# A change to a kernel

A Trainium2 kernel in raw Bass. Each change is traced through the code before it is run; then its result is given, and at the end why.

## The inputs

From the reference program:

~~~python
D_MODEL = 1024
BATCH = 1
SEQ = 1024
DEPTH = 1
HEAD_DIM = 64
BLOCK = 128
WINDOW = 128
A_Q_HEADS = 8
A_KV_HEADS = 2
A_GROUP = A_Q_HEADS // A_KV_HEADS
B_HEADS = 8
N_BRANCHES = 2
ROPE_THETA = 10000.0
RMS_EPS = 1e-6
_ffn_raw = (8 * D_MODEL + 2) // 3
D_FF = ((_ffn_raw + 255) // 256) * 256
A_Q_W = A_Q_HEADS * HEAD_DIM
A_KV_W = A_KV_HEADS * HEAD_DIM
B_W = B_HEADS * HEAD_DIM
GATE_W = N_BRANCHES * D_MODEL
IN_SPLITS = [A_Q_W, A_KV_W, A_KV_W, B_W, B_W, B_W, B_HEADS, GATE_W]
IN_OFFSETS = list(np.cumsum(IN_SPLITS)[:-1])
IN_W = int(sum(IN_SPLITS))
N_ADA = 6
kernel_name = "hybrid_swa_sink_fox_gated_block"
_drawn_inputs = setup_inputs
def setup_inputs(seed: int = 0) -> dict:
    key = jax.random.key(seed)
    ks = jax.random.split(key, 20)
    f32 = jnp.float32
    nrm = lambda k, shape, s: jax.random.normal(k, shape, f32) * s
    x = nrm(ks[0], (BATCH, SEQ, D_MODEL), 1.0)
    c = nrm(ks[1], (BATCH, D_MODEL), 1.0)
    positions = jnp.broadcast_to(jnp.arange(SEQ, dtype=jnp.int32), (BATCH, SEQ))
    w_ada = nrm(ks[2], (DEPTH, D_MODEL, N_ADA * D_MODEL), 0.5 * D_MODEL ** -0.5)
    b_ada = nrm(ks[3], (DEPTH, N_ADA * D_MODEL), 0.01)
    g_pre_mix = 1.0 + nrm(ks[4], (DEPTH, D_MODEL), 0.05)
    g_post_mix = 1.0 + nrm(ks[5], (DEPTH, D_MODEL), 0.05)
    w_in = nrm(ks[6], (DEPTH, D_MODEL, IN_W), D_MODEL ** -0.5)
    b_f = 1.0 + nrm(ks[7], (DEPTH, B_HEADS), 0.1)
    sinks = nrm(ks[8], (DEPTH, A_Q_HEADS), 0.5)
    w_branch_a = nrm(ks[9], (DEPTH, A_Q_W, D_MODEL), A_Q_W ** -0.5)
    w_branch_b = nrm(ks[10], (DEPTH, B_W, D_MODEL), B_W ** -0.5)
    w_out = nrm(ks[11], (DEPTH, D_MODEL, D_MODEL), D_MODEL ** -0.5)
    g_pre_ffn = 1.0 + nrm(ks[12], (DEPTH, D_MODEL), 0.05)
    g_post_ffn = 1.0 + nrm(ks[13], (DEPTH, D_MODEL), 0.05)
    w_ffn_in = nrm(ks[14], (DEPTH, D_MODEL, 2 * D_FF), D_MODEL ** -0.5)
    w_ffn_out = nrm(ks[15], (DEPTH, D_FF, D_MODEL), D_FF ** -0.5)
    return {"x": x, "c": c, "positions": positions, "w_ada": w_ada, "b_ada": b_ada,
            "g_pre_mix": g_pre_mix, "g_post_mix": g_post_mix, "w_in": w_in, "b_f": b_f,
            "sinks": sinks, "w_branch_a": w_branch_a, "w_branch_b": w_branch_b,
            "w_out": w_out, "g_pre_ffn": g_pre_ffn, "g_post_ffn": g_post_ffn,
            "w_ffn_in": w_ffn_in, "w_ffn_out": w_ffn_out}
def setup_inputs(seed=0):
    import zlib
    import numpy as np
    out = dict(_drawn_inputs(seed))
    spreads = {}
    factors = {'b_ada': 3.299, 'b_f': 4.09, 'sinks': 8.0, 'g_post_ffn': 2.702}
    for name, (base, spread) in spreads.items():
        noise = np.random.default_rng([zlib.crc32(name.encode()), seed]).standard_normal(out[name].shape)
        drawn = base * np.exp(spread * noise) if base else spread * noise
        out[name] = __import__('jax').numpy.asarray(drawn.astype(out[name].dtype))
    for name, factor in factors.items():
        out[name] = (out[name] * factor).astype(out[name].dtype)
    return out
~~~

## The kernel

This version passes the check below. Parts that the changes do not touch are left out, as marked.

~~~python
from contextlib import ExitStack
import math
import concourse.bass as bass
from concourse import mybir
F32 = mybir.dt.float32
F32R = mybir.dt.float32r
BF16 = mybir.dt.bfloat16
I32 = mybir.dt.int32
ALU = mybir.AluOpType
ACT = mybir.ActivationFunctionType
P = 128
HALF = 64
NT = 512
# ... lines 14 to 21 left out
def hybrid_layer(nc, x, c, positions, w_ada, b_ada, g_pre_mix, g_post_mix, w_in, b_f, sinks,
                 w_branch_a, w_branch_b, w_out, g_pre_ffn, g_post_ffn, w_ffn_in, w_ffn_out,
                 inv_freq, out):
    S, D = x.shape[1], x.shape[2]
    NTOK = S // P
    KD = D // P
    CH = S // NT
    FT = w_ffn_out.shape[1] // P
    DFF = FT * P
# ... lines 31 to 35 left out
    C_QB = C_VA + A_KV * HD
    C_KB = C_QB + B_H * HD
# ... lines 38 to 44 left out
    VA_AT = F_AT + B_H
    SM = 1.0 / math.sqrt(HD)
    assert (S, D, HD, VB_W, A_Q, B_H) == (1024, 1024, 64, 512, 8, 8)
# ... lines 48 to 53 stand in the diff
    def at(name, off, shape, dt=F32):
        return nc.alloc_sbuf_tensor_at(name, shape, dt, offset=base + off)
    cursor = [0]
# ... lines 57 to 94 left out
    P_END = (cursor[0] + 63) // 64 * 64
    H0 = P_END
    W0 = H0 + 64 * KB
# ... lines 98 to 137 left out
    ncum = at("ncum", R0 + 106 * KB, [B_H, S])
    oa_raw = at("oa_raw", R0 + 40 * KB, [P, 4, S])
    oa_hl = [at("oa_hi", R0 + 56 * KB, [P, 4, S], F32R), at("oa_lo", R0 + 40 * KB, [P, 4, S], F32R)]
    ob_raw = at("ob_raw", R0 + 16 * KB, [P, 4, S])
    ob_hl = [at("ob_hi", R0, [P, 4, S], F32R), at("ob_lo", R0 + 16 * KB, [P, 4, S], F32R)]
    merged = at("merged", R0 + 72 * KB, [P, KD, S])
# ... lines 144 to 147 left out
    grow = at("grow", R0 + CS, [P, 2, D])
    woraw = at("woraw", R0 + CS + 8 * KB, [P, 2, D])
    wo_at = [R0 + (40 + 8 * k) * KB for k in range(4)] + [R0 + 8 * k * KB for k in range(4)]
    wo_hl = [[at(f"wo_{s}{k}", o + 4 * i * KB, [P, D], F32R) for i, s in enumerate(("hi", "lo"))]
             for k, o in enumerate(wo_at)]
    xr = at("xr", R0 + CS + 8 * KB, [P, 2, D])
    x1 = at("x1", R0 + 72 * KB, [P, 2, D])
    xn = at("xn", R0 + 80 * KB, [P, 4, D])
    htmp2 = at("htmp2", R0 + 96 * KB, [P, 2, NT])
    junk2 = at("junk2", R0 + 100 * KB, [P, D])
    junk_x = at("junk_x", R0 + CS - 8 * KB, [P, D])
    diag = at("diag", R0 + 36 * KB, [P, 4, P])
    KH = KD // 2
    h_new = [at(f"h_new{k}", R0 + (64 + 2 * k) * KB, [P, NT]) for k in range(KD)]
    h_old = [at(f"h_old{k}", R0 + (96 + 2 * k if k < KH else 72 + 2 * k) * KB, [P, NT]) for k in range(KD)]
    T_AT = {"T1": (h_old, 0), "T3": (h_new, 0), "T2": (h_new, KH), "T4": (h_old, KH)}
    t_hl = {name: [at(f"{name}_{s}", R0 + (16 * n + 8 * i) * KB, [P, KH, NT], F32R) for i, s in enumerate(("hi", "lo"))]
# ... lines 165 to 167 left out
    ws_hl = [[at(f"ws_{s}{i}", R0 + (o + 2 * h) * KB, [P, KH, P], F32R) for h, s in enumerate(("hi", "lo"))]
             for i, o in enumerate(ws_at)]
    s_tmp = [at(f"s_tmp{i}", R0 + CS + (8 + 2 * i) * KB, [P, KH, P]) for i in range(4)]
    p1c, p5c, u_sum = [at(name, W0 + (8 + 2 * i) * KB, [P, NT]) for i, name in enumerate(("p1c", "p5c", "u_sum"))]
# ... lines 172 to 178 stand in the diff
    b_keep = [at(f"b_keep{j}", keep_at[2 * j + 1], [P, NT]) for j in range(KF)]
    s_keep = [at(f"s_keep{j}", R0 + (40 + 2 * j) * KB, [P, NT]) for j in range(KF)]
    dn_raw = [at(f"dn_raw{r}", H0 + (32 * (r // 4) + 4 * (r % 4)) * KB, [P, NT]) for r in range(RING)]
    dn_at = [W0 + 16 * KB, R0 + 88 * KB, W0] + [R0 + 8 * n * KB for n in range(RING - 3)]
    da_hl = [[at(f"da_{h}{n}", o + 2 * i * KB, [P, NT], F32R) for i, h in enumerate(("hi", "lo"))] for n, o in enumerate(dn_at)]
    db_hl = [[at(f"db_{h}{n}", o + (4 + 2 * i) * KB, [P, NT], F32R) for i, h in enumerate(("hi", "lo"))]
             for n, o in enumerate(dn_at)]
    c11, c22, usum, c12 = [[at(f"{name}_{tt}", H0 + (o + 2 * tt) * KB, [P, NT]) for tt in range(4)]
                           for name, o in (("c11", 16), ("c22", 24), ("usum", 48), ("c12", 56))]
    x1r = at("x1r", R0 + 40 * KB, [P, 4, D])
    fin = at("fin", R0 + 80 * KB, [P, 2, D])
    junk3 = at("junk3", W0 + 14 * KB, [P, NT])
    A_T, B_P = 2 * NTOK, 4
# ... lines 192 to 238 left out
    N_PROJ = len(chunks)
# ... lines 240 to 274 left out
    for pb in range(B_P):
        first = 14 + 4 * pb if pb < B_P - 1 else N_PROJ
        for nth, counts in enumerate(PAIR_FILL):
            gap = step0(pb) + PAIR_EVAC[pb == B_P - 1][nth]
            made = 0
            for k, count in counts.items():
                mm_at[step0(pb) + k].append((first + nth, made, made + count))
                made += count
            assert made == 3 * KD
            evac_at[gap].append(first + nth)
            fills[first + nth] = (list(counts), gap)
# ... lines 286 to 298 left out
    N_FF = N_ATT + N_BR
# ... lines 300 to 304 left out
    PLAIN = 2
    NW = FT - PLAIN
    T_ORDER = [(name, k) for name in T_AT for k in range(KH)]
    T_LO = {name: KH * (n + 1) for n, name in enumerate(T_AT)}
    WS_FREE = (T_LO["T3"], T_LO["T3"], T_LO["T2"], T_LO["T2"], T_LO["T4"], T_LO["T4"], T_LO["T1"])
    PRODUCTS = ("P1", "P5", "P6", "P3", "P7", "P2", "P4")
# ... lines 311 to 313 left out
    def t_fp32(name, k):
        tiles, first = T_AT[name]
        return tiles[first + k]
# ... lines 317 to 352 stand in the diff
            return (a_keep if what == "A11" else b_keep)[j][:, :]
        return dn_raw[raw_no[m, what] % RING][:, :]
    def dn_left(m):
        name, j = dn_step_of(m)
        if name in ("P5", "P6", "P3"):
# ... lines 358 to 367 stand in the diff
        return KF * (p + 1) + 5 + tt
    evacs = {}
# ... lines 370 to 384 left out
    with ExitStack() as ctx:
        PS = ctx.enter_context(nc.psum_tensor("PS", [P, 8, NT], F32))
        def sem(name):
            return ctx.enter_context(nc.semaphore(name))
# ... lines 389 to 392 left out
        tile_in = [sem(f"tile_in{k}") for k in range(KD)]
# ... lines 394 to 429 left out
        ff_ready, silu_ok, ff_ok = sem("ff_ready"), sem("silu_ok"), sem("ff_ok")
        t_old, t_sum, t_hi, t_lo = sem("t_old"), sem("t_sum"), sem("t_hi"), sem("t_lo")
        raw_in = [sem("raw_in0"), sem("raw_in1")]
# ... lines 433 to 439 stand in the diff
        done = [sem("done0"), sem("done1")]
        block = ctx.enter_context(nc.Block())
# ... lines 442 to 447 left out
        w_fo_v = w_ffn_out[0].rearrange("(k p) n -> p k n", p=P)
# ... lines 449 to 452 left out
        def _(sp):
# ... lines 454 to 460 left out
            for k in range(KD):
                sp.dma_start(wvraw[:, k, 0:VB_W + B_H], w_in_v[:, k, C_VB:C_VB + VB_W + B_H]).then_inc(tile_in[k], 16)
                sp.dma_start(wvraw[:, k, VB_W + B_H:WV], w_in_v[:, k, C_VA:C_VA + VA_W]).then_inc(tile_in[k], 16)
# ... lines 464 to 467 left out
            def load_unit(n):
# ... lines 469 to 472 left out
                elif n < 5:
                    for f, col in enumerate((C_QA + UNIT_PAIR[n] * HD, C_QA + (UNIT_PAIR[n] + 4) * HD)):
                        sp.dma_start(wraw[:, n % 2, :, f * HD:(f + 1) * HD],
                                     w_in_v[:, :, col:col + HD]).then_inc(w_in_s[n % 2], 16 + 16 * f)
                else:
                    col = (C_KB, C_QB)[(n - 5) % 2] + (n - 5) // 2 * P
                    sp.dma_start(wraw[:, n % 2], w_in_v[:, :, col:col + P]).then_inc(w_in_s[n % 2], UNIT)
# ... lines 480 to 497 left out
            def load_gate_unit(n):
                q, r = divmod(n - N_ATT, 3)
                slot, col = n % 2, (q % 4) * 2 * P
# ... lines 501 to 504 left out
                elif q < 4:
                    for f in range(2):
                        sp.dma_start(wraw[f * HD:(f + 1) * HD, slot].rearrange("p (g m) n -> p g (m n)", m=2),
                                     w_a_v[f, :, :, col:col + 2 * P]).then_inc(w_in_s[slot], 16 + 16 * f)
# ... lines 509 to 558 left out
            for n in (N_FF, N_FF + 1):
                sp.wait_ge(w_split, n - 1)
                col = (n - N_FF) * DFF
                sp.dma_start(wraw[:, n % 2], w_fi_v[:, :, col:col + P]).then_inc(w_in_s[n % 2], UNIT)
# ... lines 563 to 572 left out
            def load_raw(par, tile_at):
                for j in range(2):
                    sp.dma_start(raw[par][:, j], w_fi_v[:, :, bass.ds(tile_at + j * DFF, P)]).then_inc(raw_in[par], 16)
            def store_ff(f_at, par, made):
                sp.wait_ge(ff_ok, made)
                sp.dma_start(ff_dram[bass.ds(f_at, 1)].rearrange("a p n -> p (a n)"),
# ... lines 579 to 582 left out
                sp.dma_start(wraw[:, n % 2], w_fi_v[:, :, j * DFF + P:j * DFF + 2 * P]).then_inc(w_in_s[n % 2], UNIT)
            sp.wait_ge(xt_ready, 4 * KD)
            load_raw(0, PLAIN * P)
# ... lines 586 to 596 stand in the diff
                    sp.wait_ge(fin_ok, 2 * t + hb + 1)
                    sp.dma_start(out_v[t][:, cols], fin[:, t % 2, cols]).then_inc(done[t % 2], 16)
            def consumed(m, what):
# ... lines 600 to 621 stand in the diff
                else:
# ... lines 623 to 635 stand in the diff
                    for i in range(2):
                        sp.wait_ge(x1_out[i], 16 * (NTOK // 2))
                    for t in range(4):
# ... lines 639 to 647 left out
        def _(pool):
# ... lines 649 to 670 left out
            for k in range(KD):
# ... lines 672 to 674 left out
                pool.tensor_tensor(wv_hl[1][:, k], wvraw[:, k], wv_hl[0][:, k].bitcast(F32), ALU.subtract)\
# ... lines 676 to 695 left out
            def split_outputs(f, raw, hl, loaded, hi_ok, split):
                pool.wait_ge(loaded, 16 * 4)
                pool.tensor_copy(hl[0][:, f], raw[:, f]).then_inc(hi_ok, 1)
                pool.wait_ge(hi_ok, f + 1)
                pool.tensor_tensor(hl[1][:, f], raw[:, f], hl[0][:, f].bitcast(F32), ALU.subtract).then_inc(split, 1)
            def rope_chunk(j):
# ... lines 702 to 708 left out
                pool.tensor_tensor(lo, a[:, :], hi.bitcast(F32), ALU.subtract).then_inc(rope_done, 1)
# ... lines 710 to 739 left out
            for n in range(16, N_FF):
                split_att(n)
                if n in (17, 20, 23, 25):
                    split_outputs((17, 20, 23, 25).index(n), ob_raw, ob_hl, ob_in, ob_hi_ok, ob_split)
                if n in (28, 31, 34, 36):
                    k = (28, 31, 34, 36).index(n)
                    pool.wait_ge(wo_hi_ok, k + 1)
                    pool.tensor_tensor(wo_hl[k][1][:, :], woraw[:, k % 2], wo_hl[k][0][:, :].bitcast(F32), ALU.subtract)\
# ... lines 748 to 751 left out
            for g in range(2 * KD, 4 * KD):
# ... lines 753 to 756 left out
                pool.tensor_tensor(act_hl[1][:, k, cols], tmp, act_hl[0][:, k, cols].bitcast(F32), ALU.subtract)\
                    .then_inc(h_lo, 1)
            def t_lo_part(q):
                name, k = T_ORDER[q]
                pool.wait_ge(t_hi, q + 1)
                pool.tensor_tensor(t_hl[name][1][:, k], t_fp32(name, k)[:, :], t_hl[name][0][:, k].bitcast(F32), ALU.subtract)\
                    .then_inc(t_lo, 1)
            def ws_lo_part(it, par, i):
                pool.wait_ge(fs_hi, it * (2 * NPR) + (NPR * par + i + 1))
                pool.tensor_tensor(ws_hl[i][1][:, :, :], left(par, i), ws_hl[i][0][:, :, :].bitcast(F32), ALU.subtract)\
                    .then_inc(fs_lo, 1)
            def split_plain(j):
                n = N_FF + 2 + j
                pool.wait_ge(w_hi_ok, n + 1)
                pool.tensor_tensor(w_hl[1][:, n % 2], wraw[:, n % 2], w_hl[0][:, n % 2].bitcast(F32), ALU.subtract)\
# ... lines 772 to 780 left out
            for i in range(4):
                ws_lo_part(0, 0, i)
            for q in range(12, 16):
# ... lines 784 to 803 stand in the diff
                act.wait_ge(x_in[half], 64)
                for t in range(4 * half, 4 * half + 4):
                    nc.scalar.activation(junk[:, :], xin[:, t], ACT.Square, accum_out=ssq[:, t:t + 1]).then_inc(ssq_ok, 1)
# ... lines 807 to 829 left out
            for src in (c, b_ada, g_pre_mix, g_post_mix, g_pre_ffn, g_post_ffn):
                n = src.shape[1] // P
                act.dma_start(prow[at_row:at_row + n, :], src[0].rearrange("(r p) -> r p", p=P)).then_inc(par_in, 16)
# ... lines 833 to 837 left out
            def wv_hi_part(k):
                act.wait_ge(tile_in[k], 32)
# ... lines 840 to 1008 left out
            def silu_plain(ff, ch):
                act.wait_ge(ff_ready, (1, 3, 5, 6)[2 * ff + ch])
# ... lines 1011 to 1039 left out
            def unit_hi(j):
                n = N_FF + 2 + j
                act.wait_ge(w_in_s[n % 2], UNIT * (n // 2 + 1))
                act.wait_ge(ff_ready, 3 + j)
# ... lines 1044 to 1066 left out
            with act.Fori(0, NW // 2 - 1) as it:
                for par in range(2):
                    act_pair(it, par, True)
            act_pair(NW // 2 - 1, 0, True)
            def loaded(m, what):
                q = load_no[m, what]
                act.wait_ge(tile_in[q % RING], 32 + 16 * (q // RING + 1))
            def down_hi(m):
                name, j = dn_step_of(m)
                n = m % RING
# ... lines 1077 to 1092 stand in the diff
                src = ((c11, c12) if t < 4 else (usum, c22))[hb][t % 4]
                if hb == 1:
                    act.wait_ge(dn_ev, ev_no[3 if t < 4 else 4, t % 4])
# ... lines 1096 to 1101 left out
                nc.scalar.activation(junk3[:, :], src[:, :], ACT.Square, accum_out=ssq_z[:, 2 * t + hb:2 * t + hb + 1])\
                    .then_inc(z_sq, 1)
            for m in range(3, DN):
                down_hi(m)
                if m in evacs and evacs[m][0] < 2:
                    p, tt = evacs[m]
                    act.wait_ge(dn_step, KF * (p + 1))
                    nc.scalar.activation((c11, c22)[p][tt][:, :], PS[:, dn_bank(p, tt)], ACT.Copy).then_inc(dn_copied, 1)
                if DN - KF <= m < DN - KF + NTOK:
                    z_square(m - DN + KF)
# ... lines 1112 to 1116 left out
        def _(dve):
# ... lines 1118 to 1123 left out
            def norm_var(half):
                cols = slice(4 * half, 4 * half + 4)
                dve.wait_ge(ssq_ok, 4 * half + 4)
                nc.vector.tensor_scalar(var[:, cols], ssq[:, cols], 1.0 / D, EPS, ALU.mult, ALU.add).then_inc(var_ok, 1)
# ... lines 1128 to 1160 left out
            def h_lo_part(g, scale, shift, tmp):
                k, half = g % KD, g // KD % 2
                dve.wait_ge(h_hi, g + 1)
                nc.vector.tensor_scalar(tmp[:, g % 2], act_hl[0][:, k, half * NT:(half + 1) * NT].bitcast(F32), shift[:, k:k + 1],
                                        None, ALU.subtract).then_inc(h_tmp, 1)
                dve.wait_ge(h_tmp, g + 1)
                cols = slice(half * NT, (half + 1) * NT)
                nc.vector.scalar_tensor_tensor(out=act_hl[1][:, k, cols], in0=PS[:, h_bank(g)], scalar=scale[:, k:k + 1],
                                               in1=tmp[:, g % 2], op0=ALU.mult, op1=ALU.subtract).then_inc(h_lo, 1)
            def v_lo_part(t):
# ... lines 1171 to 1176 left out
                nc.vector.tensor_tensor(vb_hl[:, t, 5:B_H, 1, :], PS[:, va_bank(t), 0:F_AT].rearrange("p (h d) -> p h d", d=HD),
                                        vb_hl[:, t, 5:B_H, 0, :].bitcast(F32), ALU.subtract).then_inc(v_taken, 1)
                dve.wait_ge(v_hi_ok, 2 * t + 2)
                nc.vector.tensor_tensor(vb_hl[:, t, 0:5, 1, :], PS[:, 5 + t % 2, 0:VB_1].rearrange("p (h d) -> p h d", d=HD),
                                        vb_hl[:, t, 0:5, 0, :].bitcast(F32), ALU.subtract).then_inc(v_taken, 1)
# ... lines 1182 to 1229 left out
            def score_stat(r):
                is_a, a, i = score_parts(r)
                src = banks(r)
# ... lines 1233 to 1272 left out
            def group_lo(gp):
                n = group_cols(gp)
                dve.wait_ge(grp_hi, gp + 1)
                nc.vector.tensor_tensor(pt_hl[gp % 3][1][:, 0:n], PS[:, 4 + gp % 2, 0:n],
                                        pt_hl[gp % 3][0][:, 0:n].bitcast(F32), ALU.subtract).then_inc(grp_lo, 1)
# ... lines 1278 to 1324 left out
            for gp in range(FIRST, NG + 1):
# ... lines 1326 to 1335 left out
                for j in evac_at[gp]:
# ... lines 1337 to 1340 left out
                    elif j < N_PROJ:
                        dve.wait_ge(proj_hi, j - N_ROPE + 1)
                        hi, lo = chunk_dst(j)
                        nc.vector.tensor_tensor(lo, PS[:, chunk_bank(j)], hi.bitcast(F32), ALU.subtract).then_inc(proj_taken, 1)
# ... lines 1345 to 1369 left out
            def merged_lo(k, half):
                cols = slice(half * NT, (half + 1) * NT)
                dve.wait_ge(m_hi_ok, half * KD + k + 1)
                nc.vector.tensor_tensor(act_hl[1][:, k, cols], merged[:, k, cols], act_hl[0][:, k, cols].bitcast(F32),
                                        ALU.subtract).then_inc(m_split, 1)
# ... lines 1375 to 1411 left out
            def residual(t):
                b = y_bank(t)
                dve.wait_ge(y_sq, t + 1)
                nc.vector.tensor_scalar(var[:, 8 + t:9 + t], ssq[:, 8 + t:9 + t], 1.0 / D, EPS, ALU.mult, ALU.add).then_inc(y_var, 1)
# ... lines 1416 to 1428 left out
            def x1_norm(t):
                dve.wait_ge(x1_sq, t + 1)
                nc.vector.tensor_scalar(var[:, 16 + t:17 + t], ssq[:, 16 + t:17 + t], 1.0 / D, EPS, ALU.mult, ALU.add).then_inc(x1_var, 1)
# ... lines 1432 to 1450 left out
            for kind, t in MIX_ORDER:
# ... lines 1452 to 1455 left out
                else:
                    if t == 1:
                        dve.wait_ge(h_lo, 3 * KD)
                        for k in range(KH):
# ... lines 1460 to 1462 left out
            def t_part(q):
                name, k = T_ORDER[q]
                out_t, in0, in1 = {"T1": (h_old[k], h_new[k], h_old[k]),
                                   "T3": (h_new[k], h_new[KH + k], h_new[k]),
                                   "T2": (h_new[KH + k], h_new[KH + k], h_old[k]),
                                   "T4": (h_old[KH + k], h_old[KH + k], h_new[KH + k])}[name]
                if name == "T1":
                    dve.wait_ge(t_old, k + 1)
                    dve.wait_ge(h_tmp, 3 * KD + k + 1)
                elif name == "T3":
                    dve.wait_ge(h_tmp, 3 * KD + KH + k + 1)
                    dve.wait_ge(h_lo, 3 * KD + k + 1)
                elif name == "T2":
                    dve.wait_ge(h_lo, 3 * KD + KH + k + 1)
                    dve.wait_ge(t_sum, KH + k + 1)
                else:
                    dve.wait_ge(t_old, KH + k + 1)
                    dve.wait_ge(t_sum, 2 * KH + k + 1)
                nc.vector.tensor_tensor(out_t[:, :], in0[:, :], in1[:, :], ALU.subtract).then_inc(t_sum, 1)
            def mult_plain(ff, ch):
                dve.wait_ge(silu_ok, 2 * ff + ch + 1)
                dve.wait_ge(ff_ready, (2, 4, 7, 8)[2 * ff + ch])
                nc.vector.tensor_tensor(sl[:, 2 * ff + ch], PS[:, 4 * (1 - ff) + 2 + ch], sl[:, 2 * ff + ch], ALU.mult)\
                    .then_inc(ff_ok, 1)
            def s_part(it, par, i, reuse):
                g, u = [[raw[par][:, j, KH * h:KH * h + KH] for h in range(2)] for j in range(2)]
                in0, in1, op = ((u[0], u[1], ALU.add), (s_tmp[0][:, :, :], g[0], ALU.subtract), (g[1], s_tmp[1][:, :, :], ALU.subtract),
                                (g[0], u[0], ALU.subtract))[i - 1]
                if i == 1:
                    dve.wait_ge(raw_in[par], it * 32 + 32)
                if reuse:
                    dve.wait_ge(fs_lo, it * (2 * NPR) + (NPR * (par - 1) + i + 1))
# ... lines 1495 to 1503 stand in the diff
                    dve.wait_ge(fs_g, it * (2 * SUMS) + (SUMS * par + c))
                dve.wait_ge(fs_copied, it * 4 + (2 * par + 1))
                nc.vector.tensor_tensor(u_sum[:, :], made(2), p1c[:, :], ALU.add).then_inc(fs_g, 1)
                dve.wait_ge(ff_out[par], it * 16 + 16)
                summed(1)
                nc.vector.tensor_tensor(gate[1], made(3), u_sum[:, :], ALU.add).then_inc(fs_g, 1)
                dve.wait_ge(fs_copied, it * 4 + (2 * par + 2))
                summed(2)
                nc.vector.tensor_tensor(gate[1], gate[1], p5c[:, :], ALU.add).then_inc(fs_g, 1)
                nc.vector.tensor_tensor(u_sum[:, :], made(4), u_sum[:, :], ALU.add).then_inc(fs_g, 1)
                summed(4)
                nc.vector.tensor_tensor(p5c[:, :], p5c[:, :], u_sum[:, :], ALU.add).then_inc(fs_g, 1)
                dve.wait_ge(fs_silu, it * 4 + (2 * par + 1))
                summed(5)
                nc.vector.tensor_tensor(gate[1], gate[1], p5c[:, :], ALU.mult).then_inc(ff_ok, 1)
                nc.vector.tensor_tensor(gate[0], made(5), p1c[:, :], ALU.add).then_inc(fs_g, 1)
                nc.vector.tensor_tensor(u_sum[:, :], made(6), u_sum[:, :], ALU.add).then_inc(fs_g, 1)
                dve.wait_ge(fs_silu, it * 4 + (2 * par + 2))
                summed(7)
                nc.vector.tensor_tensor(gate[0], gate[0], u_sum[:, :], ALU.mult).then_inc(ff_ok, 1)
# ... lines 1524 to 1528 left out
            for k in range(KH, KD):
# ... lines 1530 to 1537 left out
            with dve.Fori(0, NW // 2 - 1) as it:
                for par in range(2):
                    for i in range(1, 5):
                        s_part(it + par, 1 - par, i, True)
# ... lines 1542 to 1588 stand in the diff
                if p == 2:
                    dve.wait_ge(dn_copied, tt + 1)
# ... lines 1591 to 1597 left out
                elif p == 4:
                    nc.vector.tensor_tensor(u, bank, u, ALU.add).then_inc(dn_ev, 1)
                    dve.wait_ge(dn_ev, ev_no[4, tt] - 1)
# ... lines 1601 to 1616 stand in the diff
                halves = [fin[:, t % 2, hb * NT:(hb + 1) * NT] for hb in range(2)]
                cols = [grow[:, 1, hb * NT:(hb + 1) * NT] for hb in range(2)]
                c_l, c_r = [c[t % 4][:, :] for c in ((c11, c12) if t < 4 else (usum, c22))]
                if t == 4:
                    for tt in range(4):
                        dve.wait_ge(z_sq, SQUARES.index((4 + tt, 1)) + 1)
# ... lines 1623 to 1635 left out
                nc.vector.tensor_scalar(var[:, 24 + t:25 + t], var[:, 24 + t:25 + t], 1.0 / D, EPS, ALU.mult, ALU.add)\
# ... lines 1637 to 1640 left out
                for hb, src in ((0, halves[0]), (1, halves[1] if t < 4 else c_r)):
                    nc.vector.scalar_tensor_tensor(out=halves[hb], in0=src, scalar=rstd[:, 24 + t:25 + t],
# ... lines 1643 to 1645 left out
        def _(pe):
            def product(out_ap, lhs, rhs, first, last):
                for i, (a, b) in enumerate(TERMS):
                    ins = nc.tensor.matmul(out_ap, lhs[a], rhs[b], start=first and i == 0, stop=last and i == 2)
                return ins
            def transpose_group(g, src):
# ... lines 1652 to 1840 left out
            def times_v(gp):
# ... lines 1842 to 1851 left out
                if is_a:
                    v = [va_hl[:, max(g - 1, 0) + b, h] for b in range(1 if g == 0 else 2)]
                    c0, m = 2 * P * h, 2 * P
                    first, last = True, True
                else:
                    v = [vb_hl[:, kb, 2 * pb + h]]
                    c0, m = NT - n, n
                    first, last = kb == 0, kb == 4 * g + 3
# ... lines 1860 to 1979 left out
            for j in range(2):
# ... lines 1981 to 1986 left out
                ins.then_inc(ff_ready, 1)
            for k in range(3, KD):
                transpose_group(3 * KD + k, xn)
            for j in range(2):
# ... lines 1991 to 1993 left out
                ins.then_inc(ff_ready, 1)
            pe.wait_ge(y_taken, NTOK)
            for j in range(2):
                pe.wait_ge(w_split, N_FF + 2 + j + 1)
                for ch in range(CH):
                    for k in range(KD):
                        ins = up(1, j, ch, N_FF + 2 + j, k)
                    ins.then_inc(ff_ready, 1)
            right = {"P1": [a[:, 0:KH, 0:NT] for a in act_hl], "P2": [a[:, KH:KD, 0:NT] for a in act_hl],
                     "P3": [a[:, KH:KD, NT:2 * NT] for a in act_hl],
                     "P5": t_hl["T1"], "P6": t_hl["T2"], "P7": t_hl["T3"], "P4": t_hl["T4"]}
            T_OF = {"P5": "T1", "P6": "T2", "P7": "T3", "P4": "T4"}
# ... lines 2006 to 2010 left out
            def wino(it, par, first):
                for i, name in enumerate(PRODUCTS):
                    pe.wait_ge(fs_lo, it * (2 * NPR) + (NPR * par + i + 1))
                    if not first:
# ... lines 2015 to 2019 left out
                    for k in range(KH):
                        ins = product(PS[:, PR_BANK[i]], [w[:, k] for w in ws_hl[i]], [r[:, k] for r in right[name]],
                                      k == 0, k == KH - 1)
# ... lines 2023 to 2025 left out
            with pe.Fori(1, NW // 2) as it:
                for par in range(2):
                    wino(it, par, False)
            def down(m, tt, first, last):
                n = m % RING
# ... lines 2031 to 2041 stand in the diff
                if j == 0:
                    if p == 0:
                        pe.wait_ge(fs_copied, 2 * NW)
                        pe.wait_ge(fs_g, SUMS * (NW - 1) + 2)
                    elif p == 1:
                        pe.wait_ge(ff_ok, 4 + 2 * FT)
# ... lines 2048 to 2051 left out
                for tt in range(4):
                    ins = down(m, tt, j == 0, j == KF - 1)
                ins.then_inc(dn_step, 1)
            for m in range(DN - HELD, DN):
                operands(m)
            for tt in range(4):
                for m in range(DN - HELD, DN):
                    ins = down(m, tt, False, m == DN - 1)
# ... lines 2060 to 2067 left out
def kernel(**inputs):
# ... lines 2069 to 2074 left out
    def give(name, a):
        arrays[f"in_{name}_dram"] = a
        args.append(nc.dram_tensor(f"in_{name}_dram", a.shape, mb.dt.from_np(a.dtype), kind="ExternalInput").ap())
# ... lines 2078 to 2080 left out
    args.append(nc.dram_tensor("out_0_dram", _OUT[0], mb.dt.from_np(np.dtype(_OUT[1])), kind="ExternalOutput").ap())
    hybrid_layer(nc, *args)
    return run(nc, [arrays], core_ids=[0]).results[0]["out_0_dram"]
~~~

## The check

Each version is built for the chip and then run in the instruction-level simulator with its race detector on. The run must end, and the outputs must be finite and agree with the reference within bounds. A version can fail by a data race, a semaphore race, a deadlock, NaN or inf, wrong values, a read of memory that it has not written, or a refusal by the build. The simulator fills memory that was never written with NaN and refuses most reads of bytes that still belong to an earlier tile. The race detector takes semaphore waits and drains, with what follows from them, as order. Queue order serves between TensorE's matmuls and transposes, except in the row-tile case below; on another engine it does not order a compute instruction's write after an earlier compute instruction's read, whatever the distance. It also counts as data races, when nothing orders them, two engines on one PSUM bank and 32-partition quadrant, reads included; two matmuls from different row tiles of one tiling mode into one bank and quadrant; and two Pool instructions in which different Q7 cores both read or both write the same 16 partitions, the cores being counted from each operand's start partition. A wait on an engine's compute instruction covers its earlier compute instructions. Most reads of SBUF or PSUM bytes last written under another tensor's name are refused, padding included.

## Change 1, to the kernel above

~~~diff
--- before.py
+++ after.py
@@ -48,6 +48,7 @@
     oT_dram = nc.dram_tensor("oT_dram", (8, P, S), F32, kind="Internal").ap()
     x1_dram = nc.dram_tensor("x1_dram", (NTOK, P, D), F32, kind="Internal").ap()
     ncum_dram = nc.dram_tensor("ncum_dram", (B_H, S), F32, kind="Internal").ap()
+    w2sum_dram = nc.dram_tensor("w2sum_dram", (FT // 2, P, 4, NT), F32, kind="Internal").ap()
     ff_dram = nc.dram_tensor("ff_dram", (FT, P, S), F32, kind="Internal").ap()
     base = (nc.sbuf_base + 63) // 64 * 64
     KB = 1024
@@ -172,7 +173,9 @@
     sl = at("sl", R0 + CS - 8 * KB, [P, 4, NT])
     KF = FT // 2
     RING = 8
-    b12_at = [H0 + (32 * h + 4 * k + 2) * KB for h in range(2) for k in range(KH)]
+    b12_at = [H0 + (32 * h + 4 * k + 2) * KB for h in (1, 0) for k in range(KH)]
+    w2t = at("w2t", W0 + 16 * KB, [P, 2, D])
+    w2s = at("w2s", H0, [P, KH, S])
     keep_at = [R0 + o * KB for o in (96, 98)] + [R0 + CS + o * KB for o in (8, 10, 12, 14)] + b12_at
     keep_at += [R0 + (62 + 2 * n) * KB for n in range(2 * KF - len(keep_at))]
     a_keep = [at(f"a_keep{j}", keep_at[2 * j], [P, NT]) for j in range(KF)]
@@ -317,36 +320,24 @@
     def left(par, i):
         g, u = [[raw[par][:, j, KH * h:KH * h + KH] for h in range(2)] for j in range(2)]
         return (g[0], *(t[:, :, :] for t in s_tmp), g[1], u[1])[i]
-    LOADS = {"P1": ("A11", "B11"), "P5": ("A21", "A22", "B12"), "P6": ("B22",), "P3": ("A12", "B22"),
-             "P7": ("A21", "B22", "B12"), "P2": ("A12", "B21"), "P4": ("A22", "B21")}
-    SUMS_OF = {"P1": (), "P5": ("S1", "T1"), "P6": ("S2", "T2"), "P3": ("S4",), "P7": ("S3", "T3"), "P2": (), "P4": ("T4",)}
+    LOADS = {"P1": ("A11", "B11"), "P5": ("A21", "A22", "T1"), "P6": ("T2",), "P3": ("A12", "B22"),
+             "P7": ("A21", "T3"), "P2": ("A12", "B21"), "P4": ("A22", "T4")}
+    W2_SUMS = ("T1", "T3", "T2", "T4")
     LEFT_SUM = {"P5": "S1", "P6": "S2", "P3": "S4", "P7": "S3"}
-    RIGHT_SUM = {"P5": "T1", "P6": "T2", "P7": "T3", "P4": "T4"}
     DN = NPR * KF
-    HELD = 3
+    HELD = 5
     LEAD = 2
     def dn_step_of(m):
         return PRODUCTS[m // KF], m % KF
-    def blo_on_dve(m):
-        return m >= 3 and dn_step_of(m)[0] in ("P1", "P2", "P3")
-    load_no, raw_no, sum_no, lo_no, blo_no = {}, {}, {}, {}, {}
-    n_lo = n_blo = 0
+    load_no, raw_no, sum_no = {}, {}, {}
     for m in range(DN):
         name, j = dn_step_of(m)
         for what in LOADS[name]:
             if name != "P1":
                 raw_no[m, what] = len(load_no) - 2 * KF
             load_no[m, what] = len(load_no)
-        for what in SUMS_OF[name]:
-            sum_no[m, what] = len(sum_no) + 1
-        n_lo += 1
-        lo_no[m, "A"] = n_lo
-        if blo_on_dve(m):
-            n_blo += 1
-            blo_no[m] = n_blo
-        else:
-            n_lo += 1
-            lo_no[m, "B"] = n_lo
+        if name in LEFT_SUM:
+            sum_no[m] = len(sum_no) + 1
     def dn_src(m, what):
         name, j = dn_step_of(m)
         if name == "P1":
@@ -358,10 +349,7 @@
             return s_keep[j][:, :]
         return a_keep[j][:, :] if name == "P7" else dn_src(m, LOADS[name][0])
     def dn_right(m):
-        name, j = dn_step_of(m)
-        if name in ("P5", "P6", "P4"):
-            return b_keep[j][:, :]
-        return dn_src(m, {"P1": "B11", "P3": "B22", "P7": "B22", "P2": "B21"}[name])
+        return dn_src(m, LOADS[dn_step_of(m)[0]][-1])
     def dn_bank(p, tt):
         return (4 if p % 2 == 0 else 0) + tt
     def evac_step(p, tt):
@@ -433,7 +421,8 @@
         fs_sum, fs_hi, fs_lo, fs_prod = sem("fs_sum"), sem("fs_hi"), sem("fs_lo"), sem("fs_prod")
         fs_copied, fs_g, fs_silu = sem("fs_copied"), sem("fs_g"), sem("fs_silu")
         ff_out = [sem("ff_out0"), sem("ff_out1")]
-        dn_sum, dn_hi, dn_lo, dn_blo, dn_step = sem("dn_sum"), sem("dn_hi"), sem("dn_lo"), sem("dn_blo"), sem("dn_step")
+        dn_sum, dn_hi, dn_lo, dn_step = sem("dn_sum"), sem("dn_hi"), sem("dn_lo"), sem("dn_step")
+        w2t_in, w2_sum, w2_out = sem("w2t_in"), sem("w2_sum"), sem("w2_out")
         dn_copied, dn_ev = sem("dn_copied"), sem("dn_ev")
         z_ready, z_sq, z_var, z_rms, fin_ok = sem("z_ready"), sem("z_sq"), sem("z_var"), sem("z_rms"), sem("fin_ok")
         x1r_in = [sem(f"x1r_in{i}") for i in range(2)]
@@ -586,11 +575,21 @@
             store_ff(0, 0, 4 + 2)
             sp.wait_ge(w_split, N_FF + 4)
             load_raw(1, (PLAIN + 1) * P)
+            def load_w2(j):
+                for i in range(2):
+                    sp.dma_start(w2t[:, i], w_fo_v[:, bass.ds(j + KF * i, 1)].rearrange("p a n -> p (a n)")).then_inc(w2t_in, 16)
+            def store_w2(j):
+                sp.wait_ge(w2_sum, j * 4 + 4)
+                sp.dma_start(w2sum_dram[bass.ds(j, 1)].rearrange("a p f n -> p (a f) n"), w2s[:, :, NT:2 * NT]).then_inc(w2_out, 16)
+            sp.wait_ge(ff_ready, 8)
+            load_w2(0)
             with sp.Fori(0, NW // 2 - 1) as it:
                 for par in range(2):
                     sp.wait_ge(fs_lo, it * (2 * NPR) + NPR * (par + 1))
                     load_raw(par, it * (2 * P) + (PLAIN + 2 + par) * P)
                     store_ff(it * 2 + (1 + par), 1 - par, it * 4 + (8 + 2 * par))
+                store_w2(it)
+                load_w2(it + 1)
             def store_tile(t):
                 for hb in range(2):
                     cols = slice(hb * NT, (hb + 1) * NT)
@@ -600,22 +599,19 @@
                 name, j = dn_step_of(m)
                 if name == "P1":
                     return dn_hi, 2 * m + (1 if what == "A11" else 2)
-                if name == "P7" and what == "B22":
-                    return dn_lo, lo_no[m, "B"]
-                if name in ("P2", "P4") and what[0] == "A":
-                    return dn_lo, lo_no[m, "A"]
-                if name in ("P3", "P2") and what[0] == "B":
-                    return dn_blo, blo_no[m]
-                return dn_sum, sum_no[m, {("P5", "A21"): "S1", ("P5", "A22"): "S1", ("P5", "B12"): "T1", ("P6", "B22"): "T2",
-                                          ("P3", "A12"): "S4", ("P7", "A21"): "S3", ("P7", "B12"): "T3",
-                                          ("P4", "B21"): "T4"}[name, what]]
+                if name in LEFT_SUM and what[0] == "A":
+                    return dn_sum, sum_no[m]
+                return dn_lo, 2 * m + (1 if what[0] == "A" else 2)
             def load_down(m, what, ahead):
                 name, j = dn_step_of(m)
                 q = load_no[m, what]
                 if q >= RING:
                     sp.wait_ge(*consumed(*ahead[q - RING]))
-                row, col = int(what[1]) - 1, int(what[2]) - 1
-                if what[0] == "A":
+                row, col = int(what[1]) - 1, int(what[-1]) - 1
+                if what[0] == "T":
+                    sp.wait_ge(w2_out, 16 * (j + 1))
+                    src = w2sum_dram[j][:, W2_SUMS.index(what)]
+                elif what[0] == "A":
                     kt = j + KF * col
                     sp.wait_ge(ff_out[kt % 2], 16 * (kt // 2 + 1))
                     src = ff_dram[kt][:, NT * row:NT * row + NT]
@@ -623,13 +619,17 @@
                     src = w_fo_v[:, j + KF * row, NT * col:NT * col + NT]
                 sp.dma_start(dn_src(m, what), src).then_inc(tile_in[q % RING], 16)
             order_of_loads = list(load_no)
+            store_w2(KF - 2)
+            load_w2(KF - 1)
             store_ff(FT - 3, 1, 4 + 2 * (FT - 2))
+            store_w2(KF - 1)
             sp.wait_ge(fs_lo, NPR * NW)
             for m, what in order_of_loads[:RING]:
                 load_down(m, what, order_of_loads)
             store_ff(FT - 2, 0, 4 + 2 * (FT - 1))
             store_ff(FT - 1, 1, 4 + 2 * FT)
             sp.wait_ge(fs_prod, NPR * NW)
+            sp.wait_ge(w2_out, 16 * KF)
             for m, what in order_of_loads[RING:]:
                 load_down(m, what, order_of_loads)
                 if m == 5 * KF and what == "A12":
@@ -784,20 +784,31 @@
                 t_lo_part(q)
             for i in range(4, NPR):
                 ws_lo_part(0, 0, i)
+            def add_w2(it, what, first):
+                n = W2_SUMS.index(what)
+                b11, b12, b21, b22 = [w2t[:, i, c * NT:(c + 1) * NT] for i in range(2) for c in range(2)]
+                t1, t3, t2, t4 = [w2s[:, k, NT:2 * NT] for k in range(KH)]
+                out_t, in0, in1 = {"T1": (t1, b12, b11), "T3": (t3, b22, b12), "T2": (t2, b22, t1), "T4": (t4, b21, t2)}[what]
+                if what == "T1":
+                    pool.wait_ge(w2t_in, it * 32 + 32)
+                    if not first:
+                        pool.wait_ge(w2_out, it * 16)
+                elif what != "T3":
+                    pool.wait_ge(w2_sum, it * 4 + (1 if what == "T2" else 3))
+                pool.tensor_tensor(out_t, in0, in1, ALU.subtract).then_inc(w2_sum, 1)
+            pool.wait_ge(ff_ready, 8)
+            for what in W2_SUMS:
+                add_w2(0, what, True)
             with pool.Fori(0, NW // 2 - 1) as it:
                 for par in range(2):
                     for i in range(NPR):
                         ws_lo_part(it + par, 1 - par, i)
+                        if i in (2, 5):
+                            add_w2(it + 1, W2_SUMS[2 * par + (i == 5)], False)
             for i in range(NPR):
                 ws_lo_part(NW // 2 - 1, 1, i)
-            for m in range(DN):
-                n = m % RING
-                pool.wait_ge(dn_hi, 2 * m + 1)
-                pool.tensor_tensor(da_hl[n][1][:, :], dn_left(m), da_hl[n][0][:, :].bitcast(F32), ALU.subtract).then_inc(dn_lo, 1)
-                if not blo_on_dve(m):
-                    pool.wait_ge(dn_hi, 2 * m + 2)
-                    pool.tensor_tensor(db_hl[n][1][:, :], dn_right(m), db_hl[n][0][:, :].bitcast(F32), ALU.subtract)\
-                        .then_inc(dn_lo, 1)
+            for what in W2_SUMS:
+                add_w2(KF - 1, what, False)
         @block.scalar
         def _(act):
             def norm_rows(half):
@@ -1077,16 +1088,14 @@
                 if m >= RING:
                     act.wait_ge(dn_step, m - RING + 1)
                 if name in LEFT_SUM:
-                    act.wait_ge(dn_sum, sum_no[m, LEFT_SUM[name]])
+                    act.wait_ge(dn_sum, sum_no[m])
                 else:
                     loaded(m, LOADS[name][0])
                 nc.scalar.activation(da_hl[n][0][:, :], dn_left(m), ACT.Copy).then_inc(dn_hi, 1)
-                if name in RIGHT_SUM:
-                    act.wait_ge(dn_sum, sum_no[m, RIGHT_SUM[name]])
-                else:
-                    loaded(m, LOADS[name][1])
+                loaded(m, LOADS[name][-1])
                 nc.scalar.activation(db_hl[n][0][:, :], dn_right(m), ACT.Copy).then_inc(dn_hi, 1)
             act.wait_ge(fs_lo, NPR * NW)
+            act.wait_ge(w2_sum, 4 * KF)
             act_pair(NW // 2 - 1, 1, False, {1: 0, 3: 1, 4: 2})
             def z_square(n):
                 t, hb = SQUARES[n]
@@ -1495,9 +1504,22 @@
                 if i in (2, 3):
                     dve.wait_ge(fs_sum, it * 8 + (4 * par + i - 1))
                 nc.vector.tensor_tensor(s_tmp[i - 1][:, :, :], in0, in1, op).then_inc(fs_sum, 1)
-            def ff_pair(it, par):
+            def loaded(m, what):
+                q = load_no[m, what]
+                dve.wait_ge(tile_in[q % RING], 32 + 16 * (q // RING + 1))
+            def remainders(m):
+                n = m % RING
+                dve.wait_ge(dn_hi, 2 * m + 1)
+                nc.vector.tensor_tensor(da_hl[n][1][:, :], dn_left(m), da_hl[n][0][:, :].bitcast(F32), ALU.subtract)\
+                    .then_inc(dn_lo, 1)
+                dve.wait_ge(dn_hi, 2 * m + 2)
+                nc.vector.tensor_tensor(db_hl[n][1][:, :], dn_right(m), db_hl[n][0][:, :].bitcast(F32), ALU.subtract)\
+                    .then_inc(dn_lo, 1)
+            def ff_pair(it, par, down_before={}):
                 gate = [sl[:, 2 * par + ch] for ch in range(CH)]
                 def made(i):
+                    if i in down_before:
+                        remainders(down_before[i])
                     dve.wait_ge(fs_prod, it * (2 * NPR) + (NPR * par + i + 1))
                     return PS[:, PR_BANK[i]]
                 def summed(c):
@@ -1542,47 +1564,29 @@
                     ff_pair(it, par)
             for i in range(1, 5):
                 s_part(NW // 2 - 1, 1, i, True)
-            for par in range(2):
-                ff_pair(NW // 2 - 1, par)
-            def loaded(m, what):
-                q = load_no[m, what]
-                dve.wait_ge(tile_in[q % RING], 32 + 16 * (q // RING + 1))
+            ff_pair(NW // 2 - 1, 0)
+            ff_pair(NW // 2 - 1, 1, {2: 0, 5: 1, 6: 2})
             def add_down(m):
                 name, j = dn_step_of(m)
-                for what in SUMS_OF[name]:
-                    op = ALU.subtract
-                    if what == "S1":
-                        loaded(m, "A21")
-                        loaded(m, "A22")
-                        res, in0, in1, op = s_keep[j][:, :], dn_src(m, "A21"), dn_src(m, "A22"), ALU.add
-                    elif what == "S2":
-                        dve.wait_ge(dn_lo, lo_no[KF + j, "A"])
-                        res, in0, in1 = s_keep[j][:, :], s_keep[j][:, :], a_keep[j][:, :]
-                    elif what == "S4":
-                        loaded(m, "A12")
-                        dve.wait_ge(dn_lo, lo_no[2 * KF + j, "A"])
-                        res, in0, in1 = s_keep[j][:, :], dn_src(m, "A12"), s_keep[j][:, :]
-                    elif what == "S3":
-                        loaded(m, "A21")
-                        dve.wait_ge(dn_lo, lo_no[j, "A"])
-                        res, in0, in1 = a_keep[j][:, :], a_keep[j][:, :], dn_src(m, "A21")
-                    elif what == "T1":
-                        loaded(m, "B12")
-                        dve.wait_ge(*((dn_blo, blo_no[j]) if blo_on_dve(j) else (dn_lo, lo_no[j, "B"])))
-                        res, in0, in1 = b_keep[j][:, :], dn_src(m, "B12"), b_keep[j][:, :]
-                    elif what == "T2":
-                        loaded(m, "B22")
-                        dve.wait_ge(dn_lo, lo_no[KF + j, "B"])
-                        res, in0, in1 = b_keep[j][:, :], dn_src(m, "B22"), b_keep[j][:, :]
-                    elif what == "T3":
-                        loaded(m, "B22")
-                        loaded(m, "B12")
-                        res, in0, in1 = dn_src(m, "B22"), dn_src(m, "B22"), dn_src(m, "B12")
-                    else:
-                        loaded(m, "B21")
-                        dve.wait_ge(dn_lo, lo_no[2 * KF + j, "B"])
-                        res, in0, in1 = b_keep[j][:, :], dn_src(m, "B21"), b_keep[j][:, :]
-                    nc.vector.tensor_tensor(res, in0, in1, op).then_inc(dn_sum, 1)
+                if name not in LEFT_SUM:
+                    return
+                what, op = LEFT_SUM[name], ALU.subtract
+                if what == "S1":
+                    loaded(m, "A21")
+                    loaded(m, "A22")
+                    res, in0, in1, op = s_keep[j][:, :], dn_src(m, "A21"), dn_src(m, "A22"), ALU.add
+                elif what == "S2":
+                    dve.wait_ge(dn_lo, 2 * (KF + j) + 1)
+                    res, in0, in1 = s_keep[j][:, :], s_keep[j][:, :], a_keep[j][:, :]
+                elif what == "S4":
+                    loaded(m, "A12")
+                    dve.wait_ge(dn_lo, 2 * (2 * KF + j) + 1)
+                    res, in0, in1 = s_keep[j][:, :], dn_src(m, "A12"), s_keep[j][:, :]
+                else:
+                    loaded(m, "A21")
+                    dve.wait_ge(dn_lo, 2 * j + 1)
+                    res, in0, in1 = a_keep[j][:, :], a_keep[j][:, :], dn_src(m, "A21")
+                nc.vector.tensor_tensor(res, in0, in1, op).then_inc(dn_sum, 1)
             def evac_down(p, tt):
                 dve.wait_ge(dn_step, KF * (p + 1))
                 bank, u = PS[:, dn_bank(p, tt)], usum[tt][:, :]
@@ -1601,16 +1605,11 @@
                     nc.vector.tensor_tensor(c22[tt][:, :], c22[tt][:, :], u, ALU.add).then_inc(dn_ev, 1)
                 else:
                     nc.vector.tensor_tensor(c11[tt][:, :], bank, c11[tt][:, :], ALU.add).then_inc(dn_ev, 1)
-            for m in range(LEAD):
-                add_down(m)
-            for m in range(DN):
+            for m in range(3, DN):
                 if m + LEAD < DN:
                     add_down(m + LEAD)
-                if blo_on_dve(m):
-                    n = m % RING
-                    dve.wait_ge(dn_hi, 2 * m + 2)
-                    nc.vector.tensor_tensor(db_hl[n][1][:, :], dn_right(m), db_hl[n][0][:, :].bitcast(F32), ALU.subtract)\
-                        .then_inc(dn_blo, 1)
+                if m >= 3:
+                    remainders(m)
                 if m in evacs and evacs[m][0] >= 2:
                     evac_down(*evacs[m])
             for t in range(NTOK):
@@ -2031,11 +2030,7 @@
                 return product(PS[:, dn_bank(m // KF, tt)], [h[:, tt * P:(tt + 1) * P] for h in da_hl[n]],
                                [h[:, :] for h in db_hl[n]], first, last)
             def operands(m):
-                if blo_on_dve(m):
-                    pe.wait_ge(dn_blo, blo_no[m])
-                    pe.wait_ge(dn_lo, lo_no[m, "A"])
-                else:
-                    pe.wait_ge(dn_lo, lo_no[m, "B"])
+                pe.wait_ge(dn_lo, 2 * m + 2)
             for m in range(DN - HELD):
                 p, j = divmod(m, KF)
                 operands(m)
~~~

### Trace

1. The diff, hunk by hunk.
- `w2sum_dram` is added, shape (FT // 2, P, 4, NT) = (11, 128, 4, 512).
- `b12_at` is reordered to `for h in (1, 0)`. `w2t` (W0+16 KB, 8 KB) and `w2s` (H0, 16 KB) are added.
- `LOADS` takes T1, T2, T3, T4 from DRAM. `SUMS_OF`, `RIGHT_SUM`, `blo_on_dve`, `lo_no`, `blo_no` go. `HELD` becomes 5.
- `dn_right` becomes the last load of a step.
- Semaphores: `dn_blo` goes; `w2t_in`, `w2_sum`, `w2_out` come.
- SP: `load_w2` and `store_w2` before, inside and after its `Fori`. `consumed` and `load_down` are rewritten.
- Pool: `add_w2` before, inside and after its `Fori`; its final remainder loop is removed.
- ACT: right operand waits on `loaded`; `w2_sum` 4*KF is awaited before the last pair.
- DVE: `remainders` takes over both lo parts; m = 0..2 sit inside the last `ff_pair`.
- PE: `operands` waits `dn_lo` 2m+2.

2. Constants. D_FF = 2816, so FT = 22, KF = 11, NW = 20. There are seven products, so `NPR` is 7 and the loop strides `2 * NPR` are 14. KH = 4, DN = 77. The `Fori(0, NW // 2 - 1)` loops of SP, Pool, ACT and DVE run it = 0..8.

3. Layout. Does `w2s` hit live data? Only `[:, :, NT:2 * NT]` is used, at H0+4k+2 KB for k = 0..3. If `act_hl[0]` lies at H0, that is its rows 0:KH, columns NT:, which `right` never names for P1, P2 or P3. The plain matmuls that read those columns end at `ff_ready` 8, and Pool has `pool.wait_ge(ff_ready, 8)` before the first sum. `dn_raw` takes the other 2 KB of each 4 KB. The placement of `act_hl` is left out, so this is no firmer than that.

4. `b12_at` order. `keep_at` has six entries, then the h=1 four, then the h=0 four (indices 10 to 13). The first eight down loads are P1 steps 0..3, which use indices 0..7, so none lands in `w2s`. The remaining loads follow `sp.wait_ge(w2_out, 16 * KF)`. The reorder serves its purpose.

5. `w2t` against `da_hl[0]`/`db_hl[0]`, both at W0+16 KB. ACT's `down_hi(0)` comes after `act.wait_ge(w2_sum, 4 * KF)` = 44, which Pool's last T4 gives, so all reads of `w2t` are past. That alias is ordered.

6. Algebra. T1 = b12-b11, T3 = b22-b12, T2 = b22-t1, T4 = b21-t2. These agree with the removed DVE forms. The slots T1, T3, T2, T4 = 0..3 match `W2_SUMS.index(what)`. T2 waits `w2_sum` 4it+1 and T4 waits 4it+3, which are the counts after T1 and after T2.

7. Does `load_w2(j + 1)` overwrite `w2t` too early? `store_w2(j)` first waits `w2_sum` 4j+4, after Pool's last read. Does T1 overwrite `w2s` under the store? `pool.wait_ge(w2_out, it * 16)` requires every earlier store. Memory is guarded in both directions; the price is that Pool now depends on SP's position, which needs tracing.

8. SP, by hand, it = 0. Before the loop `load_w2(0)` gives `w2t_in` 32. In the body:
- par 0: `sp.wait_ge(fs_lo, it * (2 * NPR) + NPR * (par + 1))` asks for 7.
- par 1: it asks for 14.
- Only after both par trips: `store_w2(it)` and `load_w2(it + 1)`, which bring `w2_out` to 16 and `w2t_in` to 64.

9. Pool, by hand. Each `ws_lo_part` increments `fs_lo` by one. The prologue runs `ws_lo_part(0, 0, i)` for i = 0..3, then for i = 4..6, so `fs_lo` = 7. PE's wait `it * (2 * NPR) + (NPR * par + i + 1)` confirms the numbering: 1..7 belong to (0,0) and 8..14 to (0,1). Then `add_w2(0, ...)` four times gives `w2_sum` 4.
In the loop, it = 0, par = 0 runs `ws_lo_part(0, 1, i)`. After i = 0, 1, 2, `fs_lo` = 10. At i = 2 the line `add_w2(it + 1, W2_SUMS[2 * par + (i == 5)], False)` emits T1 of 1, whose waits are `w2t_in` 1*32+32 = 64 and, as `first` is False, `w2_out` 16.

10. Who can raise those? `w2t_in` is incremented only in `load_w2`. The first call gave 32, and the next call is the last statement of SP's body for it = 0. To get there SP needs `fs_lo` 14. Pool stands at 10, and increments 11..14 come from i = 3..6 of the same par trip, which follow the blocked `add_w2` in Pool's stream. Pool waits on SP and SP waits on Pool.

11. Can something break the cycle? The SP calls might belong to the inner loop: no, `store_w2(it)` and `load_w2(it + 1)` are indented one level less than `load_raw(par, ...)`, at the level of `for par`. Another `fs_lo` producer: among the printed lines only `ws_lo_part` increments it. Lines 772 to 780 are left out, but the numbering in PE's wait and in `ws_lo_part`'s own `fs_hi` wait leaves no room for extra counts; an extra would also disturb the unchanged waits of the working loop. Pool passing its own wait is impossible: a Pool wait stops later instructions of that stream, and a wait for 64 cannot be met by 32. `w2_out` 16 is unreachable for the same reason, as `store_w2(0)` is below the same `fs_lo` 14 wait.

12. No timing is involved: the first loop trip blocks on every schedule. ACT, DVE and PE then run out of `fs_lo` for tile (0,1) as well. `wino(0, 1, ...)` in PE needs `fs_lo` 11 for i = 3, one more than Pool gives.

13. Remaining places. `w2_sum` totals: prologue 4, loop 9*4 = 36, tail 4, sum 44 = 4*KF. In the last pair, `remainders(0)` stands before product 2 and needs `dn_hi` 1 and 2 from ACT's dict `{1: 0, 3: 1, 4: 2}`; the body of `act_pair` is left out, so its order against the silu waits is not judged. `S2` waits `dn_lo` 2*(KF+j)+1, the A remainder of P5 step j, which DVE issued earlier, so it does not block itself. `operands` at 2m+2 matches two increments per m. All of these come after the loop.

14. Weighing. Memory guards, algebra and totals hold where printed. The fault is the placement of T1: Pool demands the next weight tile after `fs_lo` 10, while SP loads it only after `fs_lo` 14. It is certain and is met on the first trip, before any down-projection work. The forecast is a deadlock between Pool and SP.

Verdict before the run: it deadlocks (chance of passing: 3 in 100).

### Result

The version deadlocked.

~~~text
DeadlockException: Deadlock detected!
simulate(): machine quiescent with 5 timeline(s) still parked — deadlock:
  Core 0: PL waits for SP, SP waits for PL.
  The program has branches, so an instruction said to be still to come may never run.
  Core 0: PL is stuck at I-1789 (RegisterAlu, just before kernel.py:798): w2t_in (Sem242) is 32 and must be >= 64. SP I-660 (DMACopy, kernel.py:580) would add 16, but comes 11 instructions after I-12972, where SP is stuck; 3 more instructions would add to it.
  Core 0: SP is stuck at I-12972 (FusedRegOps, just before kernel.py:564): fs_lo (Sem231) is 10 and must be >= 14. PL I-1772 (TensorTensor, kernel.py:766) adds 1 on each pass of its loop, and PL is stuck in that loop at I-1789; 20 more instructions would add to it.
  Core 0: PE is stuck at I-11628 (EventSemaphore, just before kernel.py:1648): fs_lo (Sem231) is 10 and must be >= 11. PL I-1772 (TensorTensor, kernel.py:766) adds 1 on each pass of its loop, and PL is stuck in that loop at I-1789; 20 more instructions would add to it.
  Core 0: ACT is stuck at I-3287 (RegisterAlu, just before kernel.py:1032): fs_prod (Sem232) is 10 and must be >= 11. PE I-11640 (Matmult, kernel.py:1648) would add 1, but comes 12 instructions after I-11628, where PE is stuck; 17 more instructions would add to it.
  Core 0: DVE is stuck at I-5661 (RegisterAlu, just before kernel.py:1506): fs_lo (Sem231) is 10 and must be >= 11. PL I-1772 (TensorTensor, kernel.py:766) adds 1 on each pass of its loop, and PL is stuck in that loop at I-1789; 20 more instructions would add to it.
~~~

## Trying a fix

Steps 8 to 10 found this fault: PL is stuck at `w2t_in` 32, needing 64, and SP at `fs_lo` 10, needing 14. `store_w2(it)` and `load_w2(it + 1)` must precede SP's `fs_lo` waits; moving them keeps Pool's interleaving.

~~~diff
--- before.py
+++ after.py
@@ -585,10 +585,10 @@
             load_w2(0)
             with sp.Fori(0, NW // 2 - 1) as it:
+                store_w2(it)
+                load_w2(it + 1)
                 for par in range(2):
                     sp.wait_ge(fs_lo, it * (2 * NPR) + NPR * (par + 1))
                     load_raw(par, it * (2 * P) + (PLAIN + 2 + par) * P)
                     store_ff(it * 2 + (1 + par), 1 - par, it * 4 + (8 + 2 * par))
-                store_w2(it)
-                load_w2(it + 1)
             def store_tile(t):
                 for hb in range(2):
~~~

At the top of trip `it`, `store_w2` needs `w2_sum` 4it+4. Pool gives it in the prologue or, for later trips, between `fs_lo` 14it+6 and 14it+7, so SP's next wait asks for more anyway. Tile and store counts stay the same, and the tail still handles 9 and 10. The main risk is the last pair, where `remainders` on DVE could wait for `down_hi` behind a silu in the left-out `act_pair`. A pass is likely. Chance of passing: 82 in 100.

The patched version passed the check.

The run confirms the moved lines in the simulator; it was not run on a chip. The patch cures the cycle and keeps the change. "must precede SP's `fs_lo` waits" is too strict: only the second wait, 14 on the first trip, closes it. "asks for more anyway" fails on trip 0: `fs_lo` 7 comes before Pool's first four sums, so the first `load_raw` now waits for them. The `act_pair` risk was a guess.

## Why change 1 failed

The deciding rule comes from the code: a wait needs a producer that does not itself stand behind it. Before the change Pool's loop held only `ws_lo_part`, and the T sums were made on DVE after its loop. A chip would hang too (not run): these are real semaphore waits, and the Trainium skill's page on debugging hangs lists an unsatisfiable set of semaphore waits as a cause.

The trace in hindsight. The verdict before the run was right. Steps 8 to 10 decided it, and their counts recount correctly.

Step 12 is false in one part: "ACT, DVE and PE then run out of `fs_lo`". ACT lacks `fs_prod`, 10 where 11 is needed, which PE would have raised. Step 13 ends with "All of these come after the loop", which is false of its `w2_sum` total: 4 of those increments stand before Pool's loop and 36 inside it.

Step 3 rested on the unseen placement of `act_hl`, and step 13 left the order inside `act_pair` open. The failing run made the first four sums into `w2s` before Pool's loop and never reached the last `act_pair`; the patched version keeps those lines and passed, which settles them for the simulator only. Step 11 set the left-out lines 772 to 780 aside by the wait numbering, and the value 10 bears that out. No second fault showed.

To carry over. When a change adds a prefetch to one queue's loop and its consumer to the middle of another queue's loop, write down the semaphore count each stands behind, in the first pass and in a later one: here, in the first pass, the load stood behind `fs_lo` 14 and the consumer blocked at 10.
